# A change to a kernel

A Trainium2 kernel in raw Bass. Each change is traced through the code before it is run; then its result is given, and at the end why.

## The inputs

From the reference program:

~~~python
D_MODEL = 1024
BATCH = 1
SEQ = 256
DEPTH = 1
N_META = 16
BLOCK = 128
WINDOW = 128
ATTN_PAD = BLOCK - N_META
ATTN_WIDTH = D_MODEL // 2
HEAD_DIM = 64
N_Q_HEADS = ATTN_WIDTH // HEAD_DIM
N_KV_HEADS = 2
GQA = N_Q_HEADS // N_KV_HEADS
KV_WIDTH = N_KV_HEADS * HEAD_DIM
SSM_WIDTH = D_MODEL - ATTN_WIDTH
SSM_CH = 16
SSM_GROUPS = SSM_WIDTH // SSM_CH
SSM_STATE = 64
DT_MIN = 0.001
DT_MAX = 0.1
IN_WIDTH = ATTN_WIDTH + 2 * KV_WIDTH + SSM_WIDTH
PEER_HEADS = 8
PEER_N_KEYS = 128
PEER_EXPERTS = PEER_N_KEYS * PEER_N_KEYS
PEER_TOPK = 16
PEER_DK = 256
PEER_HALF = PEER_DK // 2
PEER_CHUNK = 256
NORM_EPS = 1e-6
MASK_VALUE = -1e30
DEPTH_2 = 2
A_HEADS = D_MODEL // (2 * HEAD_DIM)
B_HEADS = D_MODEL // (4 * HEAD_DIM)
C_HEADS = D_MODEL // (2 * HEAD_DIM)
D_HEADS = D_MODEL // (2 * HEAD_DIM)
D_KV_HEADS = D_HEADS // 4
A_W = A_HEADS * HEAD_DIM
B_W = B_HEADS * 2 * HEAD_DIM
C_W = C_HEADS * HEAD_DIM
D_W = D_HEADS * HEAD_DIM
D_KV_W = D_KV_HEADS * HEAD_DIM
MOBA_TOPK = 3
def setup_inputs(seed=0):
    out = dict(first_inputs(seed))
    for name, value in second_inputs(seed + 1).items():
        if name != "x":
            out[name + "_2"] = value
    return out
def setup_inputs(seed=0):
    import zlib
    import numpy as np
    out = dict(_drawn_inputs(seed))
    spreads = {}
    factors = {'q_norm_g': 3.518,
     'k_norm_g': 3.047,
     'attn_sinks': 38.056,
     'ssm_a_re': 8.0,
     'ssm_glu_b': 5.324,
     'attn_out_g': 3.241,
     'ssm_out_g': 3.164,
     'norm2_g': 3.062,
     'qkn_e_2': 6.618,
     'lam_e_2': 3.998,
     'subln_e_2': 4.211,
     'ln_o_2': 3.708,
     'qkn_o_2': 8.0,
     'phi_pe_2': 7.138}
    for name, (base, spread) in spreads.items():
        noise = np.random.default_rng([zlib.crc32(name.encode()), seed]).standard_normal(out[name].shape)
        drawn = base * np.exp(spread * noise) if base else spread * noise
        out[name] = jnp.asarray(drawn.astype(out[name].dtype))
    for name, factor in factors.items():
        out[name] = (out[name] * factor).astype(out[name].dtype)
    return out
~~~

## The kernel

This version passes the check below. Parts that the changes do not touch are left out, as marked.

~~~python
from contextlib import ExitStack
import numpy as np
import concourse.bass as bass
from concourse import mybir
ALU = mybir.AluOpType
ACT = mybir.ActivationFunctionType
AX = mybir.AxisListType
F32 = mybir.dt.float32
U32 = mybir.dt.uint32
P = 128
D = 1024
KT = D // P
SEQ = 256
QT = SEQ // P
META = 16
TOK = META + SEQ
DH = 64
W_HEADS = 8
EPS = 1e-6
MASKED = 1e30
# ... lines 21 to 24 left out
SC = 16
SN = 64
ST = SG * SN // P
PH = 8
NKEY = 128
TOPK = 16
# ... lines 31 to 58 left out
class Weights:
    def __init__(self, nc, ctx, dram):
        self.ring = ctx.enter_context(nc.sbuf_tensor("w_ring", [P, RING, KT, CHUNK], F32))
        self.loaded = [ctx.enter_context(nc.semaphore(f"w_loaded{i}")) for i in range(RING)]
        self.used = ctx.enter_context(nc.semaphore("w_used"))
        self.dram = dram
# ... lines 65 to 77 left out
    def at(self, i, k, a, b):
        return self.ring[:, i % RING, k, a:b]
class Signal:
    def __init__(self, sem):
        self.sem, self.base, self.added = sem, 0, 0
    def add(self, n=1):
        self.added += n
        return self.sem, n
    def at(self, n):
        return self.sem, self.base + n
    def close(self):
        self.base, self.added = self.base + self.added, 0
class Chain:
    def __init__(self, eng, sem):
        self.eng, self.sem, self.n = eng, sem, 0
    def step(self, ins):
        self.mark(ins)
        self.wait()
    def mark(self, ins):
        self.n += 1
        ins.then_inc(*self.sem.add())
    def wait(self):
        self.eng.wait_ge(*self.sem.at(self.n))
def bc(ap, n):
    return ap.unsqueeze(2).to_broadcast([ap.shape[0], ap.shape[1], n])
def bm(ap, n):
    return ap.unsqueeze(1).to_broadcast([ap.shape[0], n, ap.shape[1]])
# ... lines 105 to 108 left out
class Stage:
    def __init__(self, nc, name, core):
        self.nc, self.name, self.core = nc, name, core
        self.ctx = ExitStack()
        self.open = []
    def sb(self, name, shape, dt=F32):
        return self.ctx.enter_context(self.nc.sbuf_tensor(f"{self.name}_{name}", shape, dt))
    def sem(self, name):
        if name not in self.core.signals:
            self.core.signals[name] = Signal(self.core.enter_context(self.nc.semaphore(name)))
        self.open.append(self.core.signals[name])
        return self.open[-1]
# ... lines 121 to 127 left out
def norm_transpose(nc, core, name, t, src, gain, groups, weights, freed, meta=None, first=None):
# ... lines 129 to 134 left out
    with Stage(nc, name, core) as s:
# ... lines 136 to 140 left out
        summed, mean, root, normed, turned, placed, vchain, achain = (
            s.sem(x) for x in ("summed", "mean", "root", "normed", "turned", "placed", "vchain", "achain"))
        with nc.Block(no_gpsimd_drain=True) as block:
# ... lines 144 to 161 left out
            def _(dve):
# ... lines 163 to 175 left out
                for n, (a, rows, _, i) in enumerate(parts):
                    if groups:
# ... lines 178 to 183 left out
                        for g in range(G):
                            ins = dve.tensor_scalar(xn[0:rows, i, g * w:(g + 1) * w], a[:, g * w:(g + 1) * w],
                                                    rstd[0:rows, i * G + g:i * G + g + 1], None, ALU.mult)
                            ins.then_inc(*normed.add())
# ... lines 188 to 191 left out
            def _(pe):
                for n, (a, rows, _, i) in enumerate(parts):
                    if groups:
                        pe.wait_ge(*normed.at(G * (n + 1)))
                    for h in range(2):
# ... lines 197 to 199 left out
                        for k in range(4):
                            x = xn[0:rows, i, :] if groups else a
                            c = (4 * h + k) * P
                            ins = pe.transpose(t.PS[u % 4][:, k * P:k * P + rows], x[:, c:c + P],
                                               t.ident[0:rows, 0:rows])
                        ins.then_inc(*turned.add())
class HeadNorms:
    def __init__(self, s, groups):
# ... lines 208 to 213 left out
        self.squared, self.mean, self.root = s.sem("h_squared"), s.sem("h_mean"), s.sem("h_root")
        self.steps = s.sem("h_steps")
# ... lines 216 to 231 left out
        ch = self.chain
# ... lines 233 to 244 left out
def project(nc, core, name, t, jobs, weights, freed, loads=(), ahead=None, norms=(), spans=None):
    with Stage(nc, name, core) as s:
        summed, out_v, out_a, landed = (s.sem(x) for x in ("summed", "out_v", "out_a", "landed"))
# ... lines 248 to 256 left out
        with nc.Block(no_gpsimd_drain=True) as block:
            @block.sync
            def _(sp):
                for dst, src in loads:
                    sp.dma_start(dst, src).then_inc(*landed.add(16))
                weights.load_until(sp, freed)
                if loads:
                    sp.wait_ge(*landed.at(16 * len(loads)))
            @block.tensor
            def _(pe):
                for i, (pairs, rows, width, _, _, chunk, last) in enumerate(jobs):
# ... lines 268 to 272 left out
                    for k, (a, b) in enumerate(pairs):
                        ins = pe.matmul(t.PS[i % 6][0:rows, 0:width], a, b, start=k == 0, stop=k == n - 1)
                    ins.then_inc(*summed.add())
# ... lines 276 to 293 left out
            def _(act):
                if ahead_a is not None:
                    ahead_a(act)
                for i, (_, rows, width, dst, kind, _, _) in enumerate(jobs):
                    if not on_v[i]:
                        act.wait_ge(*summed.at(i + 1))
                        act.activation(dst, t.PS[i % 6][0:rows, 0:width], ACT.Copy).then_inc(*out_a.add())
# ... lines 301 to 311 left out
def head_norm(nc, core, name, t, parts, weights, freed, ready=()):
    with Stage(nc, name, core) as s:
        total = sum(a.shape[1] for a, _ in parts)
# ... lines 315 to 320 left out
        squared, mean, root, normed, turned, placed, vchain = (
            s.sem(x) for x in ("squared", "mean", "root", "normed", "turned", "placed", "vchain"))
# ... lines 323 to 328 left out
        with nc.Block(no_gpsimd_drain=True) as block:
# ... lines 330 to 347 left out
            def _(dve):
# ... lines 349 to 359 left out
                def scale(n):
# ... lines 361 to 389 left out
            def _(pe):
                nd = 0
                for i, (n, heads, _, _, _) in enumerate(turns):
# ... lines 393 to 401 left out
                    pe.transpose(t.PS[i % 6][:, 0:rows], x, t.ident[0:rows, 0:rows]).then_inc(*turned.add())
def attention(nc, core, name, t, units, outs, weights, freed, bias, sinks=None, twice=None):
    NU = len(units)
    R = 3
    with Stage(nc, name, core) as s:
# ... lines 407 to 411 left out
        den = s.sb("den", [P, NU])
        dsk = s.sb("dsk", [P, NU])
        rden = s.sb("rden", [P, NU])
        pt = s.sb("pt", [P, 2, 3, P])
        scored, least, expd, sunk, counted, turned, placed, mixed, written, vch = (
            s.sem(x) for x in ("scored", "least", "expd", "sunk", "counted", "turned", "placed", "mixed",
# ... lines 418 to 425 left out
        with nc.Block(no_gpsimd_drain=True) as block:
# ... lines 427 to 430 left out
            def _(pe):
                def scores(i):
# ... lines 433 to 436 left out
                    for n, (k, _) in enumerate(keys):
                        w = k.shape[1]
                        ins = pe.matmul(t.PS[i % 2][:, c:c + w], q, k, start=True, stop=True)
                        c += w
                    ins.then_inc(*scored.add())
                def turn(i):
                    pe.wait_ge(*(counted if twice is not None else expd).at(i + 1))
# ... lines 444 to 446 left out
                    for n, (k, _) in enumerate(units[i][1]):
                        w = k.shape[1]
                        ins = pe.transpose(t.PS[2 + i % 2][0:w, n * P:(n + 1) * P], pc[:, i % R, c:c + w],
                                           t.ident[:, :])
                        c += w
                    ins.then_inc(*turned.add())
                def mix(i):
                    _, keys, _, o, (c0, c1) = units[i]
                    pe.wait_ge(*placed.at(i + 1))
                    for n, (k, v) in enumerate(keys):
                        w = k.shape[1]
                        ins = pe.matmul(t.PS[4 + o][:, c0:c1], pt[0:w, i % 2, n, :], v, start=n == 0,
                                        stop=n == len(keys) - 1)
                    ins.then_inc(*mixed.add())
# ... lines 461 to 468 left out
            def _(dve):
                ch = Chain(dve, vch)
                def low(i):
# ... lines 472 to 474 left out
                    if i >= R:
                        dve.wait_ge(*expd.at(i - R + 1))
# ... lines 477 to 479 left out
                def count(i):
                    w = sum(k.shape[1] for k, _ in units[i][1])
                    dve.wait_ge(*expd.at(i + 1))
                    if i >= R:
                        dve.wait_ge(*turned.at(i - R + 1))
                    dve.tensor_tensor_reduce(pc[:, i % R, 0:w], pr[:, i % R, 0:w], twice(i), 1.0, 0.0,
                                             ALU.mult, ALU.add, den[:, i:i + 1]).then_inc(*counted.add())
# ... lines 487 to 503 left out
                def out(o):
                    dst, rows = outs[o]
                    a, b = first_u[o], last[o] + 1
                    dve.wait_ge(*expd.at(b))
# ... lines 508 to 518 left out
                    dve.tensor_tensor(dst, ps, bc(rden[:, a:b], w), ALU.mult).then_inc(*written.add())
# ... lines 520 to 530 left out
            def _(act):
                for i in range(NU):
# ... lines 533 to 537 left out
                    act.activation(pr[:, i % R, 0:w], sb_[:, i % R, 0:w], ACT.Exp, bias=mn[:, i:i + 1],
                                   scale=-1.0, **kw).then_inc(*expd.add())
                    if sinks is not None:
                        act.activation(dsk[:, i:i + 1], sinks(i), ACT.Exp, bias=mn[:, i:i + 1],
                                       scale=-1.0).then_inc(*sunk.add())
class SsmTables:
# ... lines 544 to 549 left out
    def work(self, s):
# ... lines 551 to 553 left out
        dt_, th, mag, nr, ni, den, u1, u2, frac, kk = (self.dt, self.th, self.mag, self.nr, self.ni, self.den,
                                                       self.u1, self.u2, self.frac, self.kk)
        dts, turns_out, sines, tch = (s.sem(x) for x in ("dts", "turns_out", "sines", "tch"))
# ... lines 557 to 586 left out
        def scalar(act):
# ... lines 588 to 591 left out
            act.activation(SIN[:, :, :], wv[:, :, :], ACT.Sin, scale=6.283185).then_inc(*sines.add())
            act.activation(COS[:, :, :], COS[:, :, :], ACT.Sin, bias=t.col("halfpi"),
                           scale=-6.283185).then_inc(*sines.add())
        return vector, scalar
def ssm(nc, core, t, tb, weights, freed):
    with Stage(nc, "ssm", core) as s:
# ... lines 598 to 601 left out
        diagd = s.sb("diagd", [P, 4, P])
# ... lines 603 to 611 left out
        loaded, coefs, vch, driven, rotated, added, scanned, turned_v, turned_p, summed = (
            s.sem(x) for x in ("loaded", "coefs", "vch", "driven", "rotated", "added",
                               "scanned", "turned_v", "turned_p", "summed"))
        geld, zturned, zplaced, gated, biased, sigd = (
            s.sem(x) for x in ("geld", "zturned", "zplaced", "gated", "biased", "sigd"))
        with nc.Block(no_gpsimd_drain=True) as block:
            @block.sync
            def _(sp):
                for a, b in ((br, "b_re"), (bi, "b_im"), (cr, "c_re"), (ci, "c_im")):
                    sp.dma_start(a[:, :, :], t.dram[b]).then_inc(*loaded.add(16))
# ... lines 622 to 625 left out
            def _(act):
                for q in range(QT):
                    act.wait_ge(*summed.at(ST + 1))
                    act.activation(z[:, q, :], t.PS[4 + q][:, :], ACT.Gelu).then_inc(*geld.add())
# ... lines 630 to 633 left out
            def _(dve):
# ... lines 635 to 680 left out
                for q in range(QT):
                    dve.wait_ge(*zturned.at(q + 1))
                    dve.tensor_copy(zT[:, :, q * P:(q + 1) * P],
                                    t.PS[q][:, :].rearrange("p (k m) -> p k m", k=4)).then_inc(*zplaced.add())
                for q in range(QT):
                    dve.wait_ge(*gated.at(q + 1))
                    dve.tensor_tensor(gl[:, q, :], t.PS[2 + q][:, :], t.row("glu_b"), ALU.add).then_inc(*biased.add())
# ... lines 688 to 712 left out
            def _(pe):
                pe.wait_ge(*loaded.at(16 * 5))
                pe.wait_ge(*coefs.at(1))
                for q in range(QT):
                    for a in range(4):
                        ins = pe.matmul(t.PS[4 + q][:, a * P:(a + 1) * P],
                                        t.uT[:, a, META + q * P:META + (q + 1) * P], diagd[:, a, :],
                                        start=a == 0, stop=a == 3, skip_group_check=True)
                ins.then_inc(*summed.add())
                def drive(j):
# ... lines 723 to 725 left out
                    pe.matmul(t.PS[2 * b][:, 0:TOK], br[:, j, :], t.uT[:, j // 4, :], start=True, stop=True)
                    pe.matmul(t.PS[2 * b + 1][:, 0:TOK], bi[:, j, :], t.uT[:, j // 4, :], start=True,
                              stop=True).then_inc(*driven.add())
                def out(j):
# ... lines 730 to 734 left out
                    for q in range(QT):
                        for x, c in ((0, cpr), (1, cnr), (2, cni), (3, cni)):
                            ins = pe.matmul(t.PS[4 + q][:, 2 * SC * j:2 * SC * (j + 1)],
                                            g4[:, b, x, q * P:(q + 1) * P], c[:, j, :], start=False,
                                            stop=x == 3, skip_group_check=True)
                    ins.then_inc(*summed.add())
# ... lines 741 to 745 left out
                for q in range(QT):
                    pe.wait_ge(*geld.at(q + 1))
                    for k in range(4):
                        ins = pe.transpose(t.PS[q][:, k * P:(k + 1) * P], z[:, q, k * P:(k + 1) * P], t.ident[:, :])
                    ins.then_inc(*zturned.add())
                for q in range(QT):
                    pe.wait_ge(*zplaced.at(q + 1))
                    for k in range(4):
                        ins = pe.matmul(t.PS[2 + q][:, :], zT[:, k, q * P:(q + 1) * P], glu_w[:, k, :],
                                        start=k == 0, stop=k == 3)
# ... lines 756 to 762 stand in the diff
        qT = s.sb("qT", [P, 2, 2, SEQ])
        queried, qcopied, scored_k, scopied, keys_in, landed = (
            s.sem(x) for x in ("queried", "qcopied", "scored_k", "scopied", "keys_in", "landed"))
        ahead_v, ahead_a = ahead(s)
        v = s.sb("v", [P, 2, TOPK])
        iu = s.sb("iu", [P, 2, TOPK], U32)
        fi = s.sb("fi", [P, 2, TOPK])
        rest = s.sb("rest", [P, TOPK * TOPK])
        cand = s.sb("cand", [P, TOPK, TOPK])
        sc = s.sb("sc", [P, 2, TOPK])
        cu = s.sb("cu", [P, TOPK], U32)
        cab = s.sb("cab", [P, 2, TOPK], U32)
        cf = s.sb("cf", [P, 2, TOPK])
        eq = s.sb("eq", [P, 2, TOPK, TOPK])
        e = s.sb("e", [P, 2, TOPK])
        ef = s.sb("ef", [P, TOPK])
        idx = s.sb("idx", [P, NI, TOPK], U32)
        nm = s.sb("nm", [P, NI])
        ex = s.sb("ex", [P, NI, TOPK])
        den = s.sb("den", [P, NI])
# ... lines 783 to 802 stand in the diff
                sp.wait_ge(*landed.at(16 * len(loads)))
            @block.vector
            def _(dve):
                ch = Chain(dve, vch)
                def top16(vals, inds, x, n):
                    r = rest[:, 0:n]
                    ch.step(dve.max(vals[:, 0:8], x))
                    ch.mark(dve.max_index(inds[:, 0:8], vals[:, 0:8], x))
                    ch.step(dve.match_replace(r, vals[:, 0:8], x, -3.0e38))
                    ch.step(dve.max(vals[:, 8:16], r))
                    ch.step(dve.max_index(inds[:, 8:16], vals[:, 8:16], r))
                def best_keys(it, side):
                    q, h = divmod(it, PH)
                    dve.wait_ge(*scopied.at(QT * (h + 1)))
                    top16(v[:, side, :], iu[:, side, :], S[:, q, 2 * h + side, :], NKEY)
                def best_pairs(it):
                    ch.mark(dve.tensor_copy(fi[:, :, :], iu[:, :, :]))
                    ch.step(dve.tensor_tensor(cand[:, :, :], bc(v[:, 0, :], TOPK), bm(v[:, 1, :], TOPK), ALU.add))
                    if it >= 2:
                        dve.wait_ge(*expd.at(it - 1))
                    scs = sc[:, it % 2, :]
                    top16(scs, cu[:, :], cand[:, :, :].rearrange("p a b -> p (a b)"), TOPK * TOPK)
                def expert_numbers(it):
                    scs = sc[:, it % 2, :]
                    ch.mark(dve.tensor_scalar(nm[:, it:it + 1], scs[:, 0:1], -1.0, None, ALU.mult))
                    ch.mark(dve.tensor_scalar(cab[:, 0, :], cu[:, :], 4, None, ALU.logical_shift_right))
                    ch.step(dve.tensor_scalar(cab[:, 1, :], cu[:, :], 15, None, ALU.bitwise_and))
                    ch.step(dve.tensor_copy(cf[:, :, :], cab[:, :, :]))
                    for side in range(2):
                        ch.step(dve.tensor_tensor(eq[:, side], bc(cf[:, side, :], TOPK), bm(t.row("iota16"), TOPK),
                                                  ALU.is_equal))
                        ch.step(dve.tensor_tensor(eq[:, side], eq[:, side], bm(fi[:, side, :], TOPK), ALU.mult))
                    ch.step(dve.tensor_reduce(e[:, :, :], eq[:, :, :, :], AX.X, ALU.add))
# ... lines 836 to 842 stand in the diff
                        part(it)
                def dot(it):
                    q = it // PH
                    for k in range(TOPK):
                        n = it * TOPK + k
                        dve.wait_ge(*ul[n % RU].at(16 * (n // RU + 1)))
                        dve.tensor_tensor_reduce(ur[:, n % RU, :], ur[:, n % RU, :], t.HN[:, q, :], 1.0, 0.0, ALU.mult,
# ... lines 850 to 872 stand in the diff
                def weigh(it):
                    act.wait_ge(*chosen.at(it + 1))
                    act.activation(ex[:, it, :], sc[:, it % 2, :], ACT.Exp, bias=nm[:, it:it + 1],
                                   accum_out=den[:, it:it + 1]).then_inc(*expd.add())
                def copy_scores(h):
                    for side in range(2):
                        act.wait_ge(*queried.at(2 * h + side + 1))
                        if h >= 2:
                            act.wait_ge(*scored_k.at(QT * (h - 1)))
                        act.activation(qT[:, h % 2, side, :], t.PS[4 + side][:, 0:SEQ],
                                       ACT.Copy).then_inc(*qcopied.add())
                    for q in range(QT):
                        act.wait_ge(*scored_k.at(QT * h + q + 1))
                        act.activation(S[:, q, 2 * h:2 * h + 2, :],
                                       t.PS[6 + q][:, 0:2 * NKEY].rearrange("p (a b) -> p a b", a=2),
                                       ACT.Copy).then_inc(*scopied.add())
                ahead_a(act)
                copy_scores(0)
                copy_scores(1)
                weigh(0)
                copy_scores(2)
                for it in range(NI):
                    if it + 3 < PH:
                        copy_scores(it + 3)
                    if it + 1 < NI:
# ... lines 898 to 910 stand in the diff
                    n = it * TOPK + k
                    if k == 0:
                        pool.wait_ge(*chosen.at(it + 1))
                    if n >= RU:
                        pool.wait_ge(*dotted.at(n - RU + 1))
                    pool.indirect_dma_start(ur[:, n % RU, :], None, t.dram["peer_u"],
                                            bass.IndirectOffsetOnAxis(ap=idx[:, it, k:k + 1], axis=0)
# ... lines 918 to 927 stand in the diff
                for it in range(NI):
                    for k in range(TOPK):
                        if it + 1 < NI:
                            rows_u(it + 1, k)
                        rows_v(it, k)
            @block.tensor
            def _(pe):
                def scores(h):
                    i = FIRST["w_query"] + h // PER
                    weights.wait(pe, i)
                    if h:
                        pe.wait_ge(*qcopied.at(2 * h))
                    for side in range(2):
                        c = (2 * (h % PER) + side) * P
                        for k in range(KT):
                            ins = pe.matmul(t.PS[4 + side][:, 0:SEQ], weights.at(i, k, c, c + P), t.XT[:, k, META:],
                                            start=k == 0, stop=k == KT - 1)
                        ins.then_inc(*queried.add())
                    if h % PER == PER - 1:
                        pe.wait_ge(*queried.at(2 * h + 2))
                        pe.sem_inc(weights.used, 1)
                    pe.wait_ge(*qcopied.at(2 * h + 2))
                    if h:
                        pe.wait_ge(*scopied.at(QT * h))
                    for q in range(QT):
                        for side in range(2):
                            ins = pe.matmul(t.PS[6 + q][:, side * NKEY:(side + 1) * NKEY],
# ... lines 955 to 976 stand in the diff
        ob = s.sb("ob", [P, QT * 4, 2 * DH])
        sq = s.sb("sq", [P, QT * 4, 2 * DH])
        ss, rt, rs = (s.sb(x, [P, QT * 4]) for x in ("ss", "rt", "rs"))
        ld = s.sb("ld", [P, 2, DH])
        le = s.sb("le", [P, 4])
        sgz, lams, lexp, vch, squared, mean, root = (
            s.sem(x) for x in ("sgz", "lams", "lexp", "vch", "squared", "mean", "root"))
        with nc.Block(no_gpsimd_drain=True) as block:
            @block.sync
            def _(sp):
                weights.load_until(sp, freed)
# ... lines 988 to 998 left out
            def _(dve):
                ch = Chain(dve, vch)
# ... lines 1001 to 1013 left out
                ch.step(dve.reciprocal(rs[:, :], rt[:, :]))
                ch.step(dve.tensor_scalar(rs[:, :], rs[:, :], 1.0 - LAM_INIT, None, ALU.mult))
                ch.step(dve.tensor_tensor(ob[:, :, :], ob[:, :, :], bc(rs[:, :], 2 * DH), ALU.mult))
                ch.step(dve.tensor_tensor(ob[:, :, :], ob[:, :, :], bm(t.row("subln"), QT * 4), ALU.mult))
# ... lines 1018 to 1022 left out
def odd_gates(nc, core, t, pj, branches, weights, freed):
    with Stage(nc, "ogate", core) as s:
# ... lines 1025 to 1027 left out
        opened, vch = s.sem("opened"), s.sem("vch")
        with nc.Block(no_gpsimd_drain=True) as block:
            @block.sync
            def _(sp):
                weights.load_until(sp, freed)
# ... lines 1033 to 1053 left out
def compress(nc, core, t, pj, ck, weights, freed):
    NC = 15
    with Stage(nc, "cmp", core) as s:
# ... lines 1057 to 1063 left out
        loaded, doubled, turned, placed, hidden, pcopied, active, done, vch = (
            s.sem(x) for x in ("loaded", "doubled", "turned", "placed", "hidden", "pcopied", "active", "done",
                               "vch"))
        with nc.Block(no_gpsimd_drain=True) as block:
            @block.sync
            def _(sp):
                sp.dma_start(w1[:, :, :, :], t.dram["phi_w1"]).then_inc(*loaded.add(16))
                sp.dma_start(w2[:, :, :], t.dram["phi_w2"]).then_inc(*loaded.add(16))
                sp.dma_start(pe_t[:, :, :], t.dram["phi_pe"]).then_inc(*loaded.add(16))
                weights.load_until(sp, freed)
            @block.vector
            def _(dve):
# ... lines 1076 to 1091 left out
                dve.tensor_copy(pcol[:, :], t.PS[4][:, 0:2]).then_inc(*pcopied.add())
# ... lines 1093 to 1095 left out
            def _(pe):
                pe.wait_ge(*doubled.at(1))
                for i in range(QT * 4):
# ... lines 1099 to 1101 left out
                    pe.transpose(t.PS[i % 4][:, 0:P], dbl[:, q, a].rearrange("p x d -> p (x d)"),
                                 t.ident[:, :]).then_inc(*turned.add())
                pe.wait_ge(*loaded.at(48))
                for x in range(2):
                    for j in range(16):
                        ins = pe.matmul(t.PS[4][:, x:x + 1], w1[:, x, j, :], pe_t[:, x, j:j + 1],
                                        start=j == 0, stop=j == 15)
                ins.then_inc(*hidden.add())
                pe.wait_ge(*placed.at(2 * QT * 4))
                for x in range(2):
                    for j in range(16):
                        rhs = KC[:, 2 * x:2 * x + 2, 2 * j:2 * j + 16 * (NC - 1) + 1:16]
                        ins = pe.matmul(t.PS[5][:, x * 2 * NC:(x + 1) * 2 * NC].rearrange("p (h n) -> p h n", h=2),
                                        w1[:, x, j, :], rhs, start=j == 0, stop=j == 15)
                ins.then_inc(*hidden.add())
                pe.wait_ge(*active.at(2))
                for x in range(2):
                    for h in range(2):
                        ins = pe.matmul(t.PS[6][0:NC, (2 * x + h) * DH:(2 * x + h + 1) * DH],
                                        hid[:, x, h * NC:(h + 1) * NC], w2[:, x, :], start=True, stop=True)
                ins.then_inc(*done.add())
# ... lines 1123 to 1136 left out
def build(nc, dram, out):
    t = Tensors()
    t.dram = dram
    with Core() as core:
        def sb(name, shape, dt=F32):
            return core.enter_context(nc.sbuf_tensor(name, shape, dt))
        t.PS = [core.enter_context(nc.psum_tensor(f"bank{i}", [P, 512], F32)) for i in range(8)]
        t.ident = sb("ident", [P, P])
# ... lines 1145 to 1149 left out
        t.bias = sb("alibi", [P, 8, 2 * P])
        t.window = sb("window", [P, 2 * P + META])
# ... lines 1152 to 1157 left out
        def save(src):
            saved = core.enter_context(nc.semaphore("saved"))
            with nc.Block(no_gpsimd_drain=True) as block:
                @block.sync
                def _(sp):
                    sp.dma_start(out.rearrange("(q p) d -> p q d", p=P), src).then_inc(saved, 16)
                    sp.wait_ge(saved, 16)
        with Stage(nc, "load", core) as s1:
            xm = s1.sb("xm", [META, D])
            with nc.Block(no_gpsimd_drain=True) as block:
                @block.sync
                def _(sp):
                    sp.dma_start(xm[:, :], dram["meta_tokens"]).then_inc(toks[2], 16)
                    for q in range(QT):
                        sp.dma_start(t.X[:, q, :], dram["x"][q * P:(q + 1) * P, :]).then_inc(toks[q], 16)
                    w.load_until(sp, 0)
                @block.scalar
                def _(act):
                    for a, n in ((t.ident[:, :], "ident"), (t.cols[:, :], "cols")):
                        act.dma_start(a, dram[n]).then_inc(base, 16)
                    for a, n in ((t.rows[:, :], "rows"), (t.window[:, :], "window")):
                        act.dma_start(a, dram[n]).then_inc(late, 16)
# ... lines 1180 to 1205 left out
                    QTt = s2.sb("QT", [P, 4, SEQ])
# ... lines 1207 to 1236 left out
        with Stage(nc, "px", core) as s1:
            t.HN = s1.sb("HN", [P, QT, D])
            S = s1.sb("S", [P, QT, 2 * PH, NKEY])
            norm_transpose(nc, core, "n3", t, t.X, "norm2", 1, w, 5)
            hss, hrt = s1.sb("hss", [P, QT]), s1.sb("hrt", [P, QT])
            def tokens_normed(st):
                hn_sum, hn_root, hn_steps = (st.sem(x) for x in ("hn_sums", "hn_roots", "hn_steps"))
# ... lines 1244 to 1280 left out
        alibi = lambda i, s=lambda h: h: t.bias[:, s(i % 8), P:] if i < 8 else t.bias[:, s(i % 8), :]
        f = FIRST["w_in_e"]
        norm_transpose(nc, core, "n4", t, t.X, "ln_e", 1, w, f)
        with Stage(nc, "ev", core) as s1:
# ... lines 1285 to 1296 left out
            with Stage(nc, "ev2", core) as s2:
# ... lines 1298 to 1301 left out
                attention(nc, core, "a3", t,
# ... lines 1303 to 1305 left out
                          w, f + 8, lambda i: alibi(i, lambda h: 2 * (h // 2) + 1))
# ... lines 1307 to 1311 left out
        with Stage(nc, "od", core) as s1:
# ... lines 1313 to 1317 left out
            with Stage(nc, "od1", core) as s2:
# ... lines 1319 to 1321 left out
                attention(nc, core, "a4", t,
                          causal(T[0], T[1], pj, lambda h: 1024 + h * DH, 512, lambda q, h: q, hcols),
                          [(t.mixed[:, q, 0:512].rearrange("p (h d) -> p h d", d=DH), None) for q in range(QT)],
                          w, f + 8, alibi)
            with Stage(nc, "od2", core) as s2:
# ... lines 1327 to 1344 left out
                attention(nc, core, "a5", t, both, outs, w, f + 8, lambda i: alibi(i % 16))
# ... lines 1346 to 1354 left out
        save(t.X[:, :, :])
def constants():
    f = np.float32
    p = np.arange(P)[:, None]
    c = np.arange(2 * P)[None, :]
    dist = p + P - c
    slopes = 2.0 ** -np.arange(1, 9)
    alibi = np.where(dist[:, None, :] >= 0, slopes[None, :, None] * dist[:, None, :], MASKED)
    window = np.concatenate([np.where((dist >= 0) & (dist < 128), 0.0, MASKED), np.zeros((P, META))], 1)
    count = (dist >= 0) * ((dist <= 128).astype(int) + (dist % 4 == 0) + (dist % 16 == 0))
# ... lines 1365 to 1371 stand in the diff
    cols = np.zeros((P, NCOLS), f)
    rows = np.zeros(NROWS, f)
    def col(name, a):
        cols[:, slice(*COLS[name])] = a
    tiles = lambda a: np.asarray(a).reshape(-1, P).T
    col("norm1", tiles(i["norm1_g"][0]))
    col("mix", tiles(np.concatenate([i["attn_out_g"][0], i["ssm_out_g"][0]])))
    col("ln_e", tiles(i["ln_e_2"][0]))
    col("ln_o", tiles(i["ln_o_2"][0]))
    col("norm2", tiles(i["norm2_g"][0]))
    twice = lambda a: np.concatenate([a, a], -1).T
# ... lines 1383 to 1386 left out
    col("lr", i["ssm_a_re"][0].reshape(ST, P).T)
    col("li", i["ssm_a_im"][0].reshape(ST, P).T)
    col("logdt", np.repeat(i["ssm_log_dt"][0], SN).reshape(ST, P).T)
    col("ssm_d", tiles(i["ssm_d"][0]))
    col("cmp_row", (np.arange(P) >= 31).astype(f)[:, None])
    col("halfpi", f(np.pi / 2))
    for name, a in (("norm2", i["norm2_g"][0]), ("subln", i["subln_e_2"][0]), ("sinks", i["attn_sinks"][0]),
                    ("glu_b", i["ssm_glu_b"][0]), ("lam", i["lam_e_2"][0].reshape(-1)),
                    ("time", np.arange(TOK)), ("iota16", np.arange(16))):
        rows[slice(*ROWS[name])] = a
    bpad = {n: np.zeros((P, ST, P), f) for n in ("b_re", "b_im")}
    cpad = {n: np.zeros((P, ST, 2 * SC), f) for n in ("c_re", "c_im")}
    for g in range(SG):
        j, h = divmod(g, 2)
# ... lines 1401 to 1405 left out
    return {
# ... lines 1407 to 1410 left out
        "keys": i["peer_sub_keys"][0].transpose(3, 0, 1, 2).reshape(P, 2 * PH, NKEY),
        "phi_w1": i["phi_w1_2"][0].reshape(2, 16, P, P).transpose(2, 0, 1, 3),
        "phi_w2": i["phi_w2_2"][0].transpose(1, 0, 2),
        "phi_pe": i["phi_pe_2"][0].reshape(2, 16, P).transpose(2, 0, 1),
        "cols": cols, "rows": np.broadcast_to(rows, (P, NROWS)), **bpad, **cpad, **constants(),
    }
def kernel(**inputs):
    import concourse.bacc as bacc
    from concourse.bass_utils import run_bass_kernel_spmd
    arrays = {k: np.ascontiguousarray(a) for k, a in layout({k: np.asarray(a) for k, a in inputs.items()}).items()}
    nc = bacc.Bacc("TRN2", target_bir_lowering=False, num_devices=1)
    dram = {k: nc.dram_tensor(f"in_{k}", a.shape, mybir.dt.from_np(a.dtype), kind="ExternalInput").ap()
            for k, a in arrays.items()}
    out = nc.dram_tensor("out", (SEQ, D), F32, kind="ExternalOutput").ap()
    build(nc, dram, out)
    r = run_bass_kernel_spmd(nc, [{f"in_{k}": a for k, a in arrays.items()}], core_ids=[0])
    return r.results[0]["out"].reshape(1, SEQ, D)
~~~

## The check

Each version is built for the chip and then run in the instruction-level simulator with its race detector on. The run must end, and the outputs must be finite and agree with the reference within bounds. A version can fail by a data race, a semaphore race, a deadlock, NaN or inf, wrong values, a read of memory that it has not written, or a refusal by the build. The simulator fills memory that was never written with NaN and refuses most reads of bytes that still belong to an earlier tile.

## Change 1, to the kernel above

~~~diff
--- before.py
+++ after.py
@@ -756,7 +756,7 @@
                     ins.then_inc(*gated.add())
 def peer(nc, core, t, S, weights, freed, loads, ahead):
     NI = QT * PH
-    RU, RV, RD = 7, 7, 3
+    RU, RV = 7, 7
     PER = CHUNK // (2 * P)
     with Stage(nc, "peer", core) as s:
         keys = s.sb("keys", [P, 2 * PH, NKEY])
@@ -783,20 +783,30 @@
         rden = s.sb("rden", [P, NI])
         dots = s.sb("dots", [P, NI, TOPK])
         A = s.sb("A", [P, NI, TOPK])
-        diag = s.sb("diag", [P, RD, P])
+        relay = s.sb("relay", [P, 2 * P + 16])
+        turn_to, group_of = relay[:, 0:P].rearrange("p (t k) -> p t k", k=TOPK), relay[:, P:P + 16]
+        spread = relay[:, P + 16:].rearrange("p (r m) -> p r m", r=4)
+        wi = s.sb("wi", [P, 8, TOPK])
+        wa = s.sb("wa", [P, 8, TOPK])
+        idxT = s.sb("idxT", [P, NI, 16], U32)
+        AT = s.sb("AT", [P, 16])
+        stat = s.sb("stat", [P, 4, 4, 32])
         ur = s.sb("ur", [P, RU, D])
         vr = s.sb("vr", [P, RV - QT, D])
         def vslot(n):
             i = n % RV
             return vr[:, i, :] if i < RV - QT else t.mixed[:, i - (RV - QT), :]
-        vch, chosen, expd, dotted, geld, acted, diagd, spent, total = (
-            s.sem(x) for x in ("vch", "chosen", "expd", "dotted", "geld", "acted", "diagd", "spent", "total"))
+        vch, chosen, expd, dotted, geld, spent, total = (
+            s.sem(x) for x in ("vch", "chosen", "expd", "dotted", "geld", "spent", "total"))
+        masked_i, relayed_i, renumbered, masked_a, relayed_a, spread_out = (
+            s.sem(x) for x in ("masked_i", "relayed_i", "renumbered", "masked_a", "relayed_a", "spread_out"))
         ul = [s.sem(f"u_loaded{i}") for i in range(RU)]
         vl = [s.sem(f"v_loaded{i}") for i in range(RV)]
         with nc.Block(no_gpsimd_drain=True) as block:
             @block.sync
             def _(sp):
                 sp.dma_start(keys[:, :, :], t.dram["keys"]).then_inc(*keys_in.add(16))
+                sp.dma_start(relay[:, :], t.dram["relay"]).then_inc(*keys_in.add(16))
                 weights.load_until(sp, freed)
                 for dst, src in loads:
                     sp.dma_start(dst, src).then_inc(*landed.add(16))
@@ -836,7 +846,27 @@
                     ch.step(dve.scalar_tensor_tensor(ef[:, :], e[:, 0, :], float(NKEY), e[:, 1, :], ALU.mult,
                                                      ALU.add))
                     dve.tensor_copy(idx[:, it, :], ef[:, :]).then_inc(*chosen.add())
+                    dve.tensor_tensor(wi[:, :, :], turn_to, bm(ef[:, :], 8), ALU.mult).then_inc(*masked_i.add())
                     dve.wait_ge(*chosen.at(it + 1))
+                    dve.wait_ge(*masked_i.at(it + 1))
+                def renumber(it):
+                    dve.wait_ge(*relayed_i.at(it + 1))
+                    dve.tensor_copy(idxT[:, it, :], t.PS[2 if it < 6 else 6][:, 0:16]).then_inc(*renumbered.add())
+                def weights_of(it):
+                    dve.wait_ge(*expd.at(it + 1))
+                    ch.step(dve.reciprocal(rden[:, it:it + 1], den[:, it:it + 1]))
+                    dve.wait_ge(*geld.at(it + 1))
+                    ch.step(dve.scalar_tensor_tensor(A[:, it, :], A[:, it, :], rden[:, it:it + 1], ex[:, it, :],
+                                                     ALU.mult, ALU.mult))
+                    dve.tensor_tensor(wa[:, :, :], turn_to, bm(A[:, it, :], 8), ALU.mult).then_inc(*masked_a.add())
+                def spread_weights(it):
+                    dve.wait_ge(*relayed_a.at(it + 1))
+                    ch.step(dve.tensor_copy(AT[:, :], t.PS[3 if it < 6 else 7][:, 0:16]))
+                    if it:
+                        dve.wait_ge(*spent.at(TOPK * it))
+                    for j in range(4):
+                        ins = dve.tensor_tensor(stat[:, j], spread, bc(AT[:, 4 * j:4 * j + 4], 32), ALU.mult)
+                    ins.then_inc(*spread_out.add())
                 choice = [lambda it: best_keys(it, 0), lambda it: best_keys(it, 1), best_pairs, expert_numbers]
                 def choose(it):
                     for part in choice:
@@ -850,23 +880,29 @@
                                                  ALU.add, dots[:, it, k:k + 1]).then_inc(*dotted.add())
                         if k % 4 == 2 and it + 2 < NI:
                             choice[k // 4](it + 2)
-                    dve.wait_ge(*expd.at(it + 1))
-                    ch.step(dve.reciprocal(rden[:, it:it + 1], den[:, it:it + 1]))
-                    dve.wait_ge(*geld.at(it + 1))
-                    dve.scalar_tensor_tensor(A[:, it, :], A[:, it, :], rden[:, it:it + 1], ex[:, it, :], ALU.mult,
-                                             ALU.mult).then_inc(*acted.add())
+                        if k == 0 and it:
+                            if it + 1 < NI:
+                                renumber(it + 1)
+                            weights_of(it - 1)
+                        if k == 1 and it:
+                            spread_weights(it - 1)
                 def finish(q):
                     dve.wait_ge(*spent.at((q + 1) * PH * TOPK))
                     for c in range(2):
                         dve.tensor_tensor(t.X[:, q, c * 512:(c + 1) * 512], t.PS[2 * q + c][:, :],
                                           t.X[:, q, c * 512:(c + 1) * 512], ALU.add).then_inc(*total.add())
                 ahead_v(dve)
-                choose(0)
-                choose(1)
+                dve.wait_ge(*keys_in.at(32))
+                for it in range(2):
+                    choose(it)
+                    if it == 0:
+                        renumber(it)
                 for it in range(NI):
                     dot(it)
                     if it == PH:
                         finish(0)
+                weights_of(NI - 1)
+                spread_weights(NI - 1)
                 finish(1)
             @block.scalar
             def _(act):
@@ -898,13 +934,6 @@
                         weigh(it + 1)
                     act.wait_ge(*dotted.at(TOPK * (it + 1)))
                     act.activation(A[:, it, :], dots[:, it, :], ACT.Gelu).then_inc(*geld.add())
-                    act.wait_ge(*acted.at(it + 1))
-                    for k in range(TOPK):
-                        n = it * TOPK + k
-                        if n >= RD:
-                            act.wait_ge(*spent.at(n - RD + 1))
-                        act.activation(diag[:, n % RD, :], t.ident[:, :], ACT.Copy,
-                                       scale=A[:, it, k:k + 1]).then_inc(*diagd.add())
             @block.gpsimd
             def _(pool):
                 def rows_u(it, k):
@@ -918,10 +947,13 @@
                                             ).then_inc(*ul[n % RU].add(16))
                 def rows_v(it, k):
                     n = it * TOPK + k
+                    g = 4 * (k % 4) + k // 4
+                    if k == 0:
+                        pool.wait_ge(*renumbered.at(it + 1))
                     if n >= RV:
                         pool.wait_ge(*spent.at(n - RV + 1))
                     pool.indirect_dma_start(vslot(n), None, t.dram["peer_v"],
-                                            bass.IndirectOffsetOnAxis(ap=idx[:, it, k:k + 1], axis=0)
+                                            bass.IndirectOffsetOnAxis(ap=idxT[:, it, g:g + 1], axis=0)
                                             ).then_inc(*vl[n % RV].add(16))
                 for k in range(TOPK):
                     rows_u(0, k)
@@ -955,22 +987,43 @@
                                             qT[:, h % 2, side, q * P:(q + 1) * P], keys[:, 2 * h + side, :],
                                             start=True, stop=True)
                         ins.then_inc(*scored_k.add())
-                pe.wait_ge(*keys_in.at(16))
+                def relay_numbers(it):
+                    pe.wait_ge(*masked_i.at(it + 1))
+                    if it:
+                        pe.wait_ge(*renumbered.at(it))
+                    if it == 6:
+                        pe.wait_ge(*scopied.at(QT * PH))
+                    pe.matmul(t.PS[2 if it < 6 else 6][:, 0:16], wi[:, :, :].rearrange("p t k -> p (t k)"), group_of, start=True,
+                              stop=True).then_inc(*relayed_i.add())
+                def relay_weights(it):
+                    pe.wait_ge(*masked_a.at(it + 1))
+                    if it:
+                        pe.wait_ge(*spread_out.at(it))
+                    pe.matmul(t.PS[3 if it < 6 else 7][:, 0:16], wa[:, :, :].rearrange("p t k -> p (t k)"), group_of, start=True,
+                              stop=True).then_inc(*relayed_a.add())
+                pe.wait_ge(*keys_in.at(32))
                 scores(0)
                 scores(1)
                 scores(2)
+                relay_numbers(0)
+                relay_numbers(1)
                 for it in range(NI):
                     q = it // PH
                     if it + 3 < PH:
                         scores(it + 3)
+                    if it + 2 < NI:
+                        relay_numbers(it + 2)
+                    relay_weights(it)
+                    pe.wait_ge(*spread_out.at(it + 1))
                     for k in range(TOPK):
                         n = it * TOPK + k
-                        pe.wait_ge(*diagd.at(n + 1))
+                        r, j = divmod(k, 4)
                         pe.wait_ge(*vl[n % RV].at(16 * (n // RV + 1)))
                         for c in range(2):
-                            ins = pe.matmul(t.PS[2 * q + c][:, :], diag[:, n % RD, :],
+                            ins = pe.matmul(t.PS[2 * q + c][32 * j:32 * j + 32, :], stat[:, j, r, :],
                                             vslot(n)[:, c * 512:(c + 1) * 512],
-                                            start=n % (PH * TOPK) == 0, stop=n % (PH * TOPK) == PH * TOPK - 1)
+                                            start=it % PH == 0 and r == 0, stop=it % PH == PH - 1 and r == 3,
+                                            skip_group_check=True)
                         ins.then_inc(*spent.add())
 def even_gates(nc, core, t, pj, o3, weights, freed):
     with Stage(nc, "egate", core) as s:
@@ -1365,7 +1418,12 @@
     qpos = (np.arange(QT)[None, :, None, None] * P + np.arange(P)[:, None, None, None])
     cend = (np.arange(15) * 16 + 31)[None, None, None, :]
     cb = np.where(cend <= qpos, slopes[None, None, :, None] * (qpos - cend), MASKED)
-    return {"ident": np.eye(P, dtype=f), "alibi": alibi.astype(f), "window": window.astype(f),
+    lane = np.arange(P)
+    turn_to = (lane[:, None] % 8 == lane[None, :] // TOPK).astype(f)
+    group_of = (lane[:, None] // 8 == np.arange(16)[None, :]).astype(f)
+    spread = (np.arange(32)[None, None, :] == 8 * np.arange(4)[None, :, None] + lane[:, None, None] // TOPK).astype(f)
+    relay = np.concatenate([turn_to, group_of, spread.reshape(P, P)], 1)
+    return {"ident": np.eye(P, dtype=f), "relay": relay, "alibi": alibi.astype(f), "window": window.astype(f),
             "count": count.astype(f), "cbias": cb.astype(f)}
 def layout(i):
     f = np.float32
~~~

### Trace

1. The hunks, in order.
 - Constants: `RD` goes.
 - Buffers: `diag` goes. `relay` [128, 272], `wi`, `wa`, `idxT`, `AT` and `stat` come. Semaphores `acted` and `diagd` go; six new ones come: `masked_i`, `relayed_i`, `renumbered`, `masked_a`, `relayed_a`, `spread_out`.
 - Sync: a second DMA on `keys_in`, which now reaches 32.
 - Vector: `expert_numbers` also writes `wi`. New `renumber`, `weights_of` and `spread_weights` read banks 2/6 and 3/7. The tail of `dot` moves to k = 0 and k = 1 of the next trip, and the prologue changes.
 - Scalar: the `diag` loop goes.
 - Pool: `rows_v` waits on `renumbered` and takes offsets from `idxT`.
 - Tensor: two relay matmuls per trip, and the main matmuls now write 32 partitions each.
 - Host: the `relay` constant.

2. Layout. `relay` holds 128 + 16 + 128 = 272 columns, equal to `2 * P + 16`. `turn_to` is [128, 8, 16], `group_of` [128, 16], `spread` [128, 4, 32]. The concatenation `[turn_to, group_of, spread]` has the same order. Both Vector and PE wait for `keys_in.at(32)`, the full sum of two DMAs. Closed.

3. Arithmetic of the relay. `wi[p, t, k]` is `ef[p, k]` where p % 8 == t. The matmul gives row (t, k), column g: the sum over p with p // 8 == g, hence `ef[8g+t, k]`. Each sum has one nonzero term, a number at most 16383. `idxT[:, it, g]` thus holds the experts of tokens 8g to 8g+7.
 For slot k, r = k // 4 and j = k % 4, and the pool uses g = 4j + r. `stat[:, j, r, m]` is `AT[p, 4j+r]` where m = 8r + p // 16. The output row is 32j + 8r + t, which is token 8g + t. The mapping is right for k = 0 (g = 0), k = 6 (r = 1, j = 2, g = 9) and k = 15 (g = 15).

4. Accumulation flags. Can one start clear another group's sum? The output is partitions 32j to 32j+31, exactly one quadrant. The Trainium skill's PSUM page says a first matmul clears the bits of the bank over the written quadrants only. Start holds at `it % PH == 0 and r == 0`, once per j and c, so each bank and quadrant is cleared once. Later r add. Output start partitions 0, 32, 64 and 96 are legal column tiles. Closed.

5. Banks. Banks 2 and 3 carry relays 0 to 5; the main sum uses banks 0 and 1 until trip 8. Relay 6 moves to bank 6 after `scopied.at(QT * PH)` = 16. It is issued in trip 4, after `scores(7)` on PE, so the wait can be met. Weights relay 6 follows it on bank 7. `spread_weights(5)` has read bank 3 long before trip 8 writes it, since PE waits `spread_out`. What `ahead_v` does is left out.

6. `stat` and `AT`. `spread_weights(it)` waits `spent.at(16 * it)`, so all main matmuls of earlier trips have read `stat`. For it = 1 that is 16, and PE reaches it without needing `spread_out` 2. `AT` is written through `ch.step` before its readers. The fourth `stat` op carries the increment; PE waits on that. `wa` is rewritten only after `spread_weights(it-1)` has waited `relayed_a`. Closed.

7. Numbers handshake. The increments of `renumbered` come only from `renumber`. Its calls: the prologue has
 `for it in range(2): choose(it)` with `if it == 0: renumber(it)`, so only `renumber(0)` there. In `dot`, `if k == 0 and it:` then `renumber(it + 1)`. For it = 0 the condition is false. For it = 1 it is `renumber(2)`; for it = 14 it is `renumber(15)`. Does anything call `renumber(1)`? No printed line does. There are 15 calls for 16 trips.

8. PE side by hand. `relay_numbers(0)`: waits `masked_i` 1, gives `relayed_i` 1. Vector's `renumber(0)` gives `renumbered` 1. `relay_numbers(1)`: waits `masked_i` 2 and `renumbered` 1, gives `relayed_i` 2. Trip 0 of the main loop: `scores(3)`, then `relay_numbers(2)`, which waits `masked_i` 3 and, by `pe.wait_ge(*renumbered.at(it))`, `renumbered` 2.

9. Vector side by hand. `choose(1)` brings `masked_i` to 2. `dot(0)` runs with `choice` parts for trip 2 at k = 2, 6, 10, 14. The u rows of trip 0 are issued by pool before any `rows_v`, needing only `dotted`. `best_keys(2, 0)` needs `scopied` 6, from `scores(2)`, already issued before the relays. At k = 14 `masked_i` becomes 3. `dot(1)` at k = 0 has its u row, issued before `rows_v(0, 0)`. Then `renumber(2)` executes `dve.wait_ge(*relayed_i.at(3))`.
 `relayed_i` 3 comes only from the matmul of `relay_numbers(2)`, which sits behind the wait for `renumbered` 2. `renumbered` 2 comes only from the copy behind Vector's wait for `relayed_i` 3. Each waits for the other.

10. Can another engine break the cycle? Scalar and pool increment neither semaphore. Pool's `rows_v(0, 0)` passes on `renumbered` 1, loads at most slots 0 to 6, and then waits `spent` 1; PE has issued no main matmul, so pool stops too. The cycle holds on every schedule.

11. The same missing call also removes an ordering. The write of `wi` for trip 2 at k = 14 of `dot(0)` has no wait on `relayed_i` 2, so nothing orders it after the PE read in `relay_numbers(1)`. The read is ready as soon as `masked_i` is 2 and `scores(2)` is done, while the write comes after most of `dot(0)`, so in time they lie far apart. A detector that works from ordering alone could report this before the stop. `idxT[:, 1, :]` would also never be written, but pool does not get that far.

12. Remaining places. Space grows by 5248 − 1536 = 3712 bytes per partition; the total cannot be formed. The `[P, 1]` offsets from `idxT` are U32 as before. All relay readers of PSUM are on Vector, which may read it, and `idxT` is written in SBUF.

13. Weighing. The certain fault is the circular wait: PE on `renumbered` 2, Vector on `relayed_i` 3, in trips 0 and 1. The unordered rewrite of `wi` comes slightly earlier in program order and is the main alternative, but it is a possible overlap only. The forecast is that the run stops for ever near the start of the expert loop.

Verdict before the run: it deadlocks (chance of passing: 2 in 100).

### Result

The version failed with a data race.

~~~text
RaceCondition: Single-core race (core 0)
WRITE(peer_wi) without proper synchronization with prior op READ(peer_wi) which is PE instruction #540, but this WRITE is only synchronized with PE instructions through #539.
Prior Instruction I-5867 :  PE Matmult wait:S[renumbered]>=1 out=[dt.float32@bank2_set:[[512, 128], [1, 16]]] in=[dt.float32@peer_relay_set+128:[[272, 128], [1, 16]], dt.float32@peer_wi_set:[[128, 128], [1, 128]]] start_tensor_calc=True stop_tensor_calc=True tile_size=(128, 128) tile_position=(0, 0)  update:S[relayed_i]++1
Current Instruction I-2103 : DVE TensorTensor out=[dt.float32@peer_wi_set:[[128, 128], [1, 128]]] in=[dt.float32@peer_relay_set:[[272, 128], [1, 128]], dt.float32@peer_ef_set:[[16, 128], [0, 8], [1, 16]]] op=AluOpType.mult  update:S[masked_i]++1
Prior Instruction Traceback:
  File
~~~

## Trying a fix

Step 11 found this. PE #540, with `wait:S[renumbered]>=1`, is `relay_numbers(1)`; the DVE write of `peer_wi` for trip 2 is ordered only through #539. The change's `if it == 0:` set it off. Making `renumber(1)` unconditional supplies `relayed_i` 2 and removes the cycle of step 9.

~~~diff
--- before.py
+++ after.py
@@ -896,6 +896,5 @@
                 for it in range(2):
                     choose(it)
-                    if it == 0:
-                        renumber(it)
+                    renumber(it)
                 for it in range(NI):
                     dot(it)
~~~

`renumber(1)` now waits for `relayed_i` 2 before `dot(0)` rewrites `wi`, gives `renumbered` 2 to `relay_numbers(2)`, and fills `idxT[:, 1, :]`. The calls number 16 for 16 trips. The new wait needs only `masked_i` 2, `renumbered` 1 and the earlier scores, so it closes no circle. What remains at risk is hidden: the banks used by `ahead_v`, the unprinted space total, and the quadrant-wise matmuls, none of which the failing run reached in full. The pass is more likely. Chance of passing: 88 in 100.

The patched version passed the check.

The run confirms that one unconditional call cures the race and lets the run end with values in bounds; a chip was not tried. "supplies `relayed_i` 2" is wrong: PE raises it, and the patch supplies Vector's wait for it. Nor was "the unprinted space total" still open: the failing version had been built and was running. Nor had that run left `ahead_v` unreached: Vector runs it before `choose(0)`, and the reported write comes later. Vector now waits for relay 1 before `dot(0)`. No part of the change is lost.

## Why change 1 failed

The rule, borne out by the message: a write needs a wait covering another engine's earlier read of the same bytes, however far apart the two usually run. Before the change there was no `wi` to rewrite; the offsets came from `idx[:, it, k:k+1]`, a row for each trip.

A chip would be harmed (not run). The engines are ordered only by semaphores, as the Trainium skill's architecture page says. The overlap itself is improbable, but by the code the same omission hangs Vector and PE.

The trace in hindsight. Step 13 went wrong, and step 11 prepared it. Step 11 found the exact pair, said that a detector working from ordering alone could report it before the stop, and left it at "could". Step 13 then ranked it as "a possible overlap only" below the circular wait. The assumption was that distance in time makes the race uncertain. The check runs with a race detector, and the missing order is there on every schedule.

The printed order settled which is met first. The write stands at k = 14 of `dot(0)`, and by step 9 nothing blocks Vector up to it. The blocking `renumber(2)` stands at k = 0 of `dot(1)`.

The circular wait of steps 7 to 10 holds on recount: 15 calls of `renumber` for 16 trips. No run shows it, because the race ended the run. The patched version does not have it, since `renumber(1)` is called there. The count 5248 − 1536 = 3712 bytes of step 12 also holds. Step 1 is wrong to list `weights_of` among the readers of banks 2/6 and 3/7: it reads no PSUM. Step 9 says that the u rows of trip 0 need only `dotted`; the first also waits for `chosen` 1, which `choose(0)` has given, so its conclusion stands.

To carry over. When a prologue skips one call of a handshake, check both what the call signals and which buffer its wait frees; if an unordered rewrite comes before the blocking wait in its engine's program order, and the other engine's read before the wait at which that engine stops, a race detector reports the rewrite first, even when the two accesses lie far apart in time.
